# A change to a kernel

A Trainium2 kernel in raw Bass. Each change is traced through the code before it is run; then its result is given, and at the end why.

## The inputs

From the reference program:

~~~python
D_MODEL = 1024
BATCH = 1
SEQ = 512
DEPTH = 2
CHUNK = 64
N_MIXERS = 2
POOL_WINDOWS = (2, 4, 8, 16)
N_POOL_GROUPS = len(POOL_WINDOWS)
POOL_GROUP_DIM = D_MODEL // N_POOL_GROUPS
CONV_WIDTH = 3
D_FF = ((8 * D_MODEL // 3 + 255) // 256) * 256
N_SUB = 3
N_MOD = 3
RMS_EPS = 1e-6
N_POOL_LAYERS = (DEPTH + 1) // 2
N_CONV_LAYERS = DEPTH // 2
DEPTH_2 = 1
GRID_W = 64
CTX_LEN = 256
HEAD_DIM = 128
N_Q_HEADS = 8
N_KV_HEADS = 2
Q_PER_KV = N_Q_HEADS // N_KV_HEADS
Q_BLOCK = 128
ROPE_THETA = 10000.0
GLA_HEADS = 4
GLA_DK = D_MODEL // (2 * GLA_HEADS)
GLA_DV = D_MODEL // GLA_HEADS
GLA_GATE_RANK = 16
GLA_GATE_NORM = 16.0
GLA_CHUNK = 64
D_FF_2 = 4 * D_MODEL
EPS = 1e-6
IN_SIZES = (
    N_KV_HEADS * HEAD_DIM,
    N_KV_HEADS * HEAD_DIM,
    GLA_HEADS * GLA_DK,
    GLA_HEADS * GLA_DV,
    GLA_GATE_RANK,
    GLA_GATE_RANK,
    N_Q_HEADS * HEAD_DIM,
    GLA_HEADS * GLA_DK,
    GLA_HEADS * GLA_DV,
    D_MODEL,
    D_MODEL,
)
N_CTX_GROUPS = 6
def setup_inputs(seed=0):
    out = dict(first_inputs(seed))
    for name, value in second_inputs(seed + 1).items():
        if name != "x":
            out[name + "_2"] = value
    return out
def setup_inputs(seed=0):
    import zlib
    import numpy as np
    out = dict(_drawn_inputs(seed))
    spreads = {}
    factors = {'ctx_2': 3.956,
     'c_ctx_2': 3.236,
     'norm1_2': 8.0,
     'q_norm_2': 8.0,
     'k_norm_2': 8.0,
     'w_gk_fwd_2': 5.098,
     'b_gk_fwd_2': 22.434,
     'w_gk_bwd_2': 4.707,
     'b_gk_bwd_2': 21.472,
     'gla_norm_2': 23.188,
     'norm2_2': 16.267}
    for name, (base, spread) in spreads.items():
        noise = np.random.default_rng([zlib.crc32(name.encode()), seed]).standard_normal(out[name].shape)
        drawn = base * np.exp(spread * noise) if base else spread * noise
        out[name] = jnp.asarray(drawn.astype(out[name].dtype))
    for name, factor in factors.items():
        out[name] = (out[name] * factor).astype(out[name].dtype)
    return out
~~~

## The kernel

This version passes the check below. Parts that the changes do not touch are left out, as marked.

~~~python
from contextlib import ExitStack
import numpy as np
import concourse.bass as bass
from concourse import mybir
P = 128
D = 1024
KD = D // P
T = 512
TC = 256
TA = T + TC
F = 2816
FH = F // P // 2
EPS = 1e-6
POOL_WINDOWS = (2, 4, 8, 16)
CONV_WIDTH = 3
HD = 128
# ... lines 17 to 20 left out
DV = 256
RANK = 16
# ... lines 23 to 36 left out
VEC_COLS = {}
# ... lines 38 to 44 left out
N_GROUPS = 8
N_MODS = 24 * N_GROUPS
IN_UNITS = FH
# ... lines 48 to 50 left out
U_POOL = FFN_UNITS
# ... lines 52 to 56 left out
U_D = U_Q + NQ // 2
U_WO = U_D + 16
# ... lines 59 to 69 left out
def host_tables():
    ident = np.eye(P, dtype=np.float32)
    half = HD // 2
# ... lines 73 to 99 left out
class At:
    def __init__(self, base, i=None, stride=0):
        self.base, self.i, self.stride = base, i, stride
# ... lines 103 to 111 left out
    def half(self):
        return At(self.base // 2, self.i, self.stride // 2)
    @property
    def slot(self):
        return self.base % 2
def wait(eng, sem, at):
    assert at.base > 0 or at.i is None
    if at.base > 0:
        eng.wait_ge(sem, at.v)
def at(n):
    return At(n)
# ... lines 123 to 136 left out
def build(nc, ins, out):
    ctx_ = ExitStack()
    with ctx_:
        def sb(name, shape, dt=F32):
            return ctx_.enter_context(nc.sbuf_tensor(name, shape, dt))
        def psum(name, shape):
            return ctx_.enter_context(nc.psum_tensor(name, shape, F32))
        def sem(name):
            return ctx_.enter_context(nc.semaphore(name))
        W_RAW = [sb(f"w_raw{s}", [P, FULL]) for s in range(2)]
        W_BASE = nc.sbuf_base
        W_HI = [sb(f"w_hi{s}", [P, FULL], F32R) for s in range(2)]
        W_LO = [sb(f"w_lo{s}", [P, FULL], F32R) for s in range(2)]
        X = sb("x_res", [P, KD, T])
        H_HI = sb("h_hi", [P, KD, TA], F32R)
        H_LO = sb("h_lo", [P, KD, TA], F32R)
        IDENT = sb("ident", [P, P])
        ONES_D = sb("ones_d", [P, 2])
        ONES = sb("ones", [P, P])
        ONES_HD = sb("ones_hd", [P, 1])
        EPS_C = sb("eps_c", [P, 1])
        VECS = sb("vecs", [P, NVEC])
        MOD_SUMS = sb("mod_sums", [P, N_MODS + 16])
# ... lines 160 to 166 stand in the diff
        PAD = (W_BASE - nc.sbuf_base) % 512
        if PAD:
            sb("pad", [P, PAD // 4])
        FLEX = sb("flex", [P, FLEX_KB * 256])
        FLEX0 = nc.sbuf_base - FLEX_KB * 1024
        def view(name, kb, shape, dt=F32):
            return nc.alloc_sbuf_tensor_at(name, shape, dt, offset=FLEX0 + int(kb * 1024))
# ... lines 174 to 179 left out
        SA = [view(f"silu_a{s}", 68 + 2 * s, [P, T]) for s in range(2)]
        GT = [view(f"g_t{s}", 72 + 2 * s, [P, T]) for s in range(2)]
        NT = GT + SA
        ZT = [view(f"pool_z{n}", 16 + 4 * n, [P, 4, 2 * P]) for n in range(2)]
        POOL = view("pool_tab", 76, [P, len(POOL_WINDOWS), 2 * P + 16])
        U_T = [view(f"conv_u{s}", 32 + 3 * s, [P, T + 2]) for s in range(2)]
        C_T = [view(f"conv_c{s}", 38 + 2 * s, [P, T]) for s in range(2)]
# ... lines 187 to 193 stand in the diff
        W_GK = view("w_gk", 21.5, [P, 2, P])
        LRT = view("low_rank", 23, [P, TA])
        KQ = view("gla_kq", 26, [P, 2, TA])
        KT, QT = KQ[:, 0, :], KQ[:, 1, 0:T]
        V = view("gla_v", 32, [P, TA // P, DV])
        BB = view("gla_b", 38, [P, 2 * TA + 4])
# ... lines 200 to 202 left out
        SG = [view(f"gla_sg{n}", 44.25 + 2 * n, [P, T]) for n in range(2)]
# ... lines 204 to 237 left out
        STAT = sb("stat", [P, 64])
        PS = psum("ps", [P, 8 * T])
        BANK = [PS[:, b * T:(b + 1) * T] for b in range(8)]
# ... lines 241 to 245 left out
        evac_done = sem("evac_done")
# ... lines 247 to 252 left out
        ada_used = [sem(f"ada_used{h}") for h in range(2)]
        mod_read = sem("mod_read")
        mod_done = sem("mod_done")
# ... lines 256 to 263 left out
        sq_made = sem("sq_made")
        sq_summed = sem("sq_summed")
        ms_made = sem("ms_made")
        rt_made = sem("rt_made")
        rs_made = sem("rs_made")
        diag_made = sem("diag_made")
# ... lines 270 to 275 stand in the diff
        pool_out = sem("pool_out")
        pool_added = sem("pool_added")
# ... lines 278 to 281 left out
        cv_3 = sem("cv_3")
        cz_made = sem("cz_made")
# ... lines 284 to 290 stand in the diff
         k_rb, k_x, k_rot, k_cos, k_sin, k_made, vs_made, q_sq, q_rot, q_rt, q_rs, q_sc, q_cos,
         q_sin, q_made, k_hi_made, k_ready, q_sum, q_hi_made, sc_made, mx_made, nb_made, p_exp,
         p_rr, p_norm, p_t, pt_made, pv_made, at_made, a_hi_made, a_ready, sig_made, y_a, y_g,
# ... lines 294 to 300 stand in the diff
            k_diag k_rb k_x k_rot k_cos k_sin k_made vs_made q_sq q_rot q_rt q_rs q_sc q_cos
            q_sin q_made k_hi_made k_ready q_sum q_hi_made sc_made mx_made nb_made p_exp
# ... lines 303 to 306 left out
        def vec(name, n=0):
            return VECS[:, VEC_COLS[name][0] + n:VEC_COLS[name][0] + n + 1]
        def vecs(name, a, b):
            return VECS[:, VEC_COLS[name][0] + a:VEC_COLS[name][0] + b]
        SUMS = KD - 2
        FFN_GROUPS = [(1, 2), (3, 4), (5, 6), (7, 8)]
# ... lines 313 to 319 stand in the diff
            for n in range(4):
                sp.dma_start(X[:, 2 * n:2 * n + 2, :], ins["x"][:, 2 * n:2 * n + 2, :]).then_inc(in_landed[n], 16)
            def unit(u, kt, width, *src):
                wait(sp, lo_done, u - 1)
                dst = W_RAW[u.slot][:, 0:kt * width * len(src)]
                if len(src) == 2:
                    dst = dst.rearrange("p (k g m) -> p k g m", k=kt, g=2)
                    for g in range(2):
                        sp.dma_start(dst[:, :, g, :], src[g]).then_inc(landed[u.slot], 16)
                else:
                    dst = dst.rearrange("p (k m) -> p k m", k=kt)
# ... lines 331 to 360 left out
            each(sp, 4, 0, 0, lambda j: unit(
                j + (U_CONV + 8), KD, 2 * P, w_cin[:, :, 0, bass.ds(j.times(2 * P).v, 2 * P)]))
            each(sp, 4, 0, 2, lambda j: unit(
                j + (U_CONV + 12), KD, 2 * P, w_cout[:, :, bass.ds(j.times(2 * P).v, 2 * P)]))
            ffn(3)
# ... lines 366 to 372 stand in the diff
                for s in range(2):
                    hd, u = At(s - 2, i, 2), At(U_G + 3 * s - 6, i, 6)
# ... lines 375 to 377 left out
                    if s == 0:
                        sp.wait_ge(wgk_zero, 1)
                    head_cols = bass.ds(hd.times(DK).v, DK)
                    sp.wait_ge(pe_done, u.v)
                    sp.dma_start(W_GK[0:RANK, 0, :], ins["w_gk_fwd_2"][0][:, head_cols]).then_inc(wgk_landed, 16)
                    sp.dma_start(W_GK[RANK:2 * RANK, 1, :], ins["w_gk_bwd_2"][0][:, head_cols]).then_inc(wgk_landed, 16)
# ... lines 384 to 415 left out
        def _(pool):
# ... lines 417 to 420 left out
            nc.gpsimd.memset(EPS_C[:], EPS).then_inc(const_ready, 1)
            pool.wait_ge(first_used, 16)
            for n in range(2):
                pool.dma_start(COND[n + 1][:], ins["conds"][n + 1:n + 2, :].broadcast_to([P, D])).then_inc(cond_2_landed, 16)
            pool.dma_start(POOL[:], ins["t_pool"]).then_inc(pool_landed, 16)
            def ada(g, k):
                wait(pool, ada_used[0], k + 8 * (g - 1))
                pool.dma_start(ADA[0][:], ins["ada_t"][:, bass.ds((k + (24 * g - 8)).v, 1), :]).then_inc(ada_landed[0], 16)
                if g < N_GROUPS:
# ... lines 430 to 435 stand in the diff
            pool.wait_ge(evac_done, U_LR)
            nc.gpsimd.memset(W_GK[0:2 * RANK], 0.0).then_inc(wgk_zero, 1)
        @block.scalar
        def _(act):
            def split_hi(u):
                act.wait_ge(landed[u.slot], (u.half().times(32) + 32).v)
                wait(act, pe_done, u - 1)
                n = unit_size(u.base)
                nc.scalar.copy(W_HI[u.slot][:, 0:n], W_RAW[u.slot][:, 0:n]).then_inc(hi_done, 1)
            def squares(r, ready, tiles=range(KD)):
                for k in tiles:
# ... lines 447 to 455 stand in the diff
            def h_hi(r, g, ahead=None):
                for k in range(KD):
                    act.wait_ge(xr_made, KD * r + k + 1)
                    nc.scalar.activation(H_HI[:, k, 0:T], NT[k % 4][:], ACT.Identity,
                                         bias=MODS[:, 24 * g + k:24 * g + k + 1]).then_inc(h_hi_made, 1)
                    if ahead is not None and k == 3:
                        split_hi(at(ahead))
            def after_ffn(f):
                return lambda k: act.wait_ge(evac_done, U_FFN[f] + FFN_UNITS - OUT_UNITS + k + 1)
            def ffn(f):
                for half in range(2):
                    base = U_FFN[f] + half * (IN_UNITS + OUT_UNITS)
                    def in_unit(j):
                        u = j + base
                        if half or j.i is not None or j.base:
                            split_hi(u + 1)
                        act.wait_ge(pe_done, (u + 1).v)
                        wait(act, evac_done, u - 1)
                        nc.scalar.activation(SA[u.slot][:], BANK[2 * u.slot][:], ACT.Silu).then_inc(silu_made, 1)
                        if f == half == 0 and j.i is None and j.base == 1:
# ... lines 476 to 487 stand in the diff
            act.dma_start(VECS[:], ins["vecs"]).then_inc(vec_landed, 16)
# ... lines 489 to 491 left out
            squares(0, lambda k: act.wait_ge(in_landed[k // 2], 16))
            split_hi(at(0))
# ... lines 494 to 526 left out
            def cv_unit(j):
# ... lines 528 to 531 left out
                wait(act, evac_done, u - 1)
                nc.scalar.copy(C_T[u.slot][:], BANK[2 * u.slot][:]).then_inc(cv_c, 1)
            each(act, 8, 2, 0, cv_unit)
            each(act, 4, 0, 0, lambda j: split_hi(j + (U_CONV + 9)))
            each(act, 4, 0, 2, lambda j: split_hi(j + (U_CONV + 13)))
            squares(5, lambda k: act.wait_ge(evac_done, U_CONV + 12 + k // 2 + 1))
# ... lines 538 to 556 stand in the diff
                    e = EL[n % 2]
                    act.wait_ge(lv_d, (hd.times(len(LEVELS)) + (n + 1)).v)
                    nc.scalar.activation(e[:, 0, :], e[:, 0, :], ACT.Exp, scale=-1.0 / 16)
                    nc.scalar.activation(e[:, 1, :], e[:, 1, :], ACT.Exp, scale=1.0 / 16).then_inc(lv_e, 1)
            with act.Fori(0, GH_ // 2) as i:
                for s in range(2):
                    hd, u = At(s, i, 2), At(U_G + 3 * s, i, 6)
                    split_hi(u + 1)
                    for d in range(2):
                        zd = hd.times(2) + (d + 1)
                        bias = VECS[:, bass.ds((hd + VEC_COLS[("b_gk_fwd_2", "b_gk_bwd_2")[d]][0]).v, 1)]
                        act.wait_ge(z_made, zd.v)
# ... lines 569 to 603 left out
            with act.Fori(0, NKV) as kv:
                for ui in range(2):
# ... lines 606 to 617 left out
                    for m in range(2):
                        a = At(2 * ui + m, kv, 4)
                        def exp_p(c):
                            act.wait_ge(nb_made, (a.times(4) + (c + 1)).v)
                            nc.scalar.activation(PP[c % 2][:], WIDE[4 + 2 * (c % 2)], ACT.Exp, bias=STAT[:, 34 + c % 2:35 + c % 2],
                                                 scale=STAT[:, 16 + 4 * m + c:17 + 4 * m + c],
# ... lines 624 to 634 left out
            for k in range(KD):
                nc.scalar.copy(A_HI[:, k, :], AT_T[:, k, :]).then_inc(a_hi_made, 1)
            for k in range(KD):
                nc.scalar.copy(L_HI[:, k, :], O_T[:, k, :]).then_inc(a_hi_made, 1)
# ... lines 639 to 645 left out
                split_hi(u + 2)
            act.wait_ge(evac_done, U_WO)
# ... lines 648 to 656 stand in the diff
                    split_hi(u + 1)
                    act.wait_ge(pe_done, (u + 1).v)
                    act.wait_ge(evac_done, u.v)
                    for m in range(2):
                        nc.scalar.activation(SA[m][:], BANK[2 * u.slot + m][:], ACT.Relu).then_inc(relu_made, 1)
# ... lines 662 to 668 left out
        def _(dve):
# ... lines 670 to 692 left out
            def modulation(g):
# ... lines 694 to 700 left out
                add = nc.vector.tensor_tensor(MODS[:, a:b], MOD_SUMS[:, a:b], VECS[:, a:b], ALU.add)
                if g == 6:
                    add = nc.vector.tensor_tensor(MODS[:, N_MODS:N_MODS + 16], MOD_SUMS[:, N_MODS:N_MODS + 16],
# ... lines 704 to 714 left out
                if g < N_GROUPS:
                    gain = vecs("norm_g", 8 * g, 8 * g + 8) if g < 6 else vecs(("norm1_2", "norm2_2")[g - 6], 0, 8)
                    last = nc.vector.scalar_tensor_tensor(GAIN[:, 8 * g:8 * g + 8], MODS[:, 24 * g + 8:24 * g + 16], 1.0,
                                                          gain, ALU.add, ALU.mult)
                    if g == 6:
                        last = nc.vector.scalar_tensor_tensor(GAIN[:, 64:72], MODS[:, N_MODS + 8:N_MODS + 16], 1.0, gain, ALU.add, ALU.mult)
                last.then_inc(mod_done, 1)
            def square_sums(r, tiles=range(KD)):
                sq = SA if r == 7 else GT
                for k in tiles:
                    if k == 1:
                        dve.wait_ge(sq_made, KD * r + 2)
                        nc.vector.tensor_tensor(SSQ[:], sq[0][:], sq[1][:], ALU.add).then_inc(sq_summed, 1)
                    elif 2 <= k < KD - 1:
# ... lines 729 to 734 stand in the diff
                dve.wait_ge(rs_made, r + 1)
                if r == 0:
                    dve.wait_ge(tab_landed, 16)
                nc.vector.tensor_tensor(DIAG[:], IDENT[:].rearrange("p (c t) -> p c t", c=1).broadcast_to([P, 4, P]),
                                        RSTD4[:, 0:4].rearrange("p (c t) -> p c t", t=1).broadcast_to([P, 4, P]), ALU.mult).then_inc(diag_made, 1)
            def normed(r, k, dst, gain):
                if k == 0:
                    dve.wait_ge(rb_made, r + 1)
                nc.vector.scalar_tensor_tensor(dst, X[:, k, :], gain, BANK[5][:], ALU.mult, ALU.mult).then_inc(xr_made, 1)
            def norm_split(r, g, ahead=None, tiles=range(KD)):
                def lo(k):
# ... lines 746 to 754 stand in the diff
                    normed(r, k, NT[k % 4][:], GAIN[:, 8 * g + k:8 * g + k + 1])
                    if k >= 1:
                        lo(k - 1)
                    if ahead is not None and k == 5:
                        split_lo(at(ahead))
                lo(KD - 1)
# ... lines 761 to 764 left out
            def ffn(f):
                for half in range(2):
# ... lines 767 to 769 left out
                    def in_unit(j):
# ... lines 771 to 773 left out
                        if j.i is not None:
                            ada(g, j - 2)
                        dve.wait_ge(silu_made, (q + 1).v)
                        nc.vector.tensor_tensor(GT[u.slot][:], SA[u.slot][:], BANK[2 * u.slot + 1][:], ALU.mult).then_inc(evac_done, 1)
                        dve.wait_ge(evac_done, (u + 1).v)
                        tile = lambda b: b[:, bass.ds(j.v, 1), :].rearrange("p a t -> p (a t)")
# ... lines 780 to 785 stand in the diff
                        split_lo(u + 1)
                        if m.i is None and m.base == 0:
# ... lines 788 to 797 stand in the diff
                if n % 2 == 0:
                    dve.wait_ge(first_landed[n // 2], 16)
                mod_column(ADA_FIRST[n // 2][:, n % 2, :], 0, at(n)).then_inc(first_used, 1)
                if n % 2:
                    square_sums(0, (n // 2,))
            split_lo(at(0))
# ... lines 804 to 842 left out
            def b_unit(j):
# ... lines 844 to 846 left out
                for a in range(2):
# ... lines 848 to 858 left out
                    nc.vector.tensor_tensor(tile(Z_LO), GT[a][:], tile(Z_HI).bitcast(F32), ALU.subtract).then_inc(z_ready, 1)
            each(dve, 4, 0, 0, b_unit)
            def out_pair(j):
                u = j + (U_CONV + 12)
                split_lo(u + 1)
                if j.i is None and j.base == 3:
                    square_sums(5, range(6))
                dve.wait_ge(pe_done, (u + 1).v)
                for a in range(2):
                    last = add_branch(j.times(2) + a, BANK[2 * u.slot + a], 4)
                last.then_inc(evac_done, 1)
# ... lines 870 to 904 stand in the diff
            nc.vector.tensor_copy(LRT[0:2 * RANK, 0:T], BANK[2 * lb][0:2 * RANK, :])
            nc.vector.tensor_copy(LRT[0:2 * RANK, T:TA], BANK[4 + lb][0:2 * RANK, 0:TC]).then_inc(evac_done, 1)
            t2x = T2[:, 0:T].rearrange("p (c t) -> p c t", c=NC_)
            am = AM[:].rearrange("p (c t) -> p c t", c=NC_)
            def decays(hd, d):
                zd = hd.times(2) + (d + 1)
                b = B[d]
                bx = b[:, 0:T].rearrange("p (c t) -> p c t", c=NC_)
                dve.wait_ge(z_out, zd.v)
                nc.vector.scalar_tensor_tensor(T2[:], T1[:], -1.0, T1[:], ALU.mult, ALU.min).then_inc(z_min, 1)
                dve.wait_ge(z_ln, zd.v)
                nc.vector.scalar_tensor_tensor(T1[:], T1[:], 0.0, T2[:], ALU.min, ALU.subtract).then_inc(g_made, 1)
                dve.wait_ge(g_made, zd.v)
                if d == 0:
                    nc.vector.tensor_tensor_scan(b[:, 0:T], KEEP[:], T1[:, 0:T], 0.0, ALU.mult, ALU.add)
                    nc.vector.tensor_tensor_scan(b[:, T:TA], KEEP[:, 0:TC], T1[:, T:TA], 0.0, ALU.min, ALU.add).then_inc(b_made, 1)
# ... lines 921 to 1053 left out
            with dve.Fori(0, NKV) as kv:
                for ui in range(2):
# ... lines 1056 to 1080 left out
                    for m in range(2):
                        a = At(2 * ui + m, kv, 4)
                        def bias(c):
# ... lines 1084 to 1110 left out
            with dve.Fori(0, KD) as i:
# ... lines 1112 to 1121 left out
                nc.vector.tensor_tensor(y, y, SGB[1][:], ALU.add).then_inc(evac_done, 1)
            for k in range(KD):
                dve.wait_ge(y_hi_made, k + 1)
                nc.vector.tensor_tensor(H_LO[:, k, 0:T], Y[:, k, :], H_HI[:, k, 0:T].bitcast(F32), ALU.subtract).then_inc(y_ready, 1)
            def out_pair(j):
# ... lines 1127 to 1139 stand in the diff
                    split_lo(u + 1)
                    for m in range(2):
# ... lines 1142 to 1144 left out
                        mul = nc.vector.tensor_tensor(GT[m][:], SA[m][:], BANK[2 * u.slot + m], ALU.mult)
# ... lines 1146 to 1166 left out
        def _(pe):
            def products(u, kt, tiles, rhs_hi, rhs_lo, ready=None, banks=None, cols=T, bank_cols=0, first=True):
# ... lines 1169 to 1174 left out
                lo = W_LO[u.slot][:, 0:n].rearrange("p (k m) -> p k m", k=kt)
                for k in range(kt):
                    if ready:
                        ready(k)
                    for m in range(tiles):
                        dst = banks[m][:, bank_cols:bank_cols + cols]
# ... lines 1181 to 1183 left out
                        last = pe.matmul(dst, lo[:, k, c], rhs_hi(k), start=False, stop=(k == kt - 1))
# ... lines 1185 to 1187 left out
            def norm(r):
                pe.wait_ge(sq_summed, SUMS * (r + 1))
# ... lines 1190 to 1196 stand in the diff
                pe.wait_ge(diag_made, r + 1)
                pe.matmul(BANK[5][:], ONES[:], DIAG[:].rearrange("p c t -> p (c t)"), start=True, stop=True).then_inc(rb_made, 1)
            def ffn(f):
                for half in range(2):
                    base = U_FFN[f] + half * (IN_UNITS + OUT_UNITS)
                    q0 = (2 * f + half) * FH
                    pe.wait_ge(lo_done, base + 1)
                    if half == 0:
                        pe.wait_ge(h_ready, H_BASE[FFN_NORM[f]] + 1)
                    def in_unit(j):
                        ready = None
# ... lines 1208 to 1213 stand in the diff
                        products(m + (base + IN_UNITS), FH, 1, h_part(G_HI), h_part(G_LO), ready).then_inc(pe_done, 1)
                    each(pe, OUT_UNITS, 2, 2, out_unit)
            pe.wait_ge(const_ready, 3)
            norm(0)
            ffn(0)
            norm(1)
            pe.wait_ge(lo_done, U_POOL + 1)
            hi = W_HI[U_POOL % 2][:].rearrange("p (g k m) -> p g k m", g=4, k=2)
            lo = W_LO[U_POOL % 2][:].rearrange("p (g k m) -> p g k m", g=4, k=2)
            def by_token(gi):
                pe.wait_ge(h_ready, H_BASE[1] + 2 * gi + 2)
                if gi >= 2:
                    pe.wait_ge(zt_made, 2 * gi - 2)
                for c in range(NC_):
                    dst = BANK[2 * (gi % 2) + c // 2][:, 2 * P * (c % 2):2 * P * (c % 2 + 1)]
# ... lines 1229 to 1234 left out
            def pooled(gi):
# ... lines 1236 to 1240 left out
                for a in range(2):
                    dst, m = BANK[4 + 3 * a], slice(a * P, (a + 1) * P)
# ... lines 1243 to 1260 left out
            def cv_unit(j):
                ready = (lambda k: pe.wait_ge(h_ready, H_BASE[4] + k + 1)) if j.base == 0 else None
                products(j + U_CONV, KD, 2, h_part(H_HI), h_part(H_LO), ready).then_inc(pe_done, 1)
            each(pe, 8, 2, 0, cv_unit)
            each(pe, 4, 0, 0, lambda j: products(j + (U_CONV + 8), KD, 2, h_part(H_HI), h_part(H_LO)).then_inc(pe_done, 1))
            def out_pair(j):
                ready = (lambda k: pe.wait_ge(z_ready, k + 1)) if j.base == 0 else None
                products(j + (U_CONV + 12), KD, 2, h_part(Z_HI), h_part(Z_LO), ready).then_inc(pe_done, 1)
# ... lines 1269 to 1285 stand in the diff
                return pe.matmul(dst, a_lo, b_hi, start=False, stop=last)
            def ctx_products(u, cols, width, dst):
                hi = W_HI[u.slot][:, 0:KD * width].rearrange("p (k m) -> p k m", k=KD)
                lo = W_LO[u.slot][:, 0:KD * width].rearrange("p (k m) -> p k m", k=KD)
                for k in range(KD):
                    last = exact(dst, hi[:, k, cols], lo[:, k, cols], H_HI[:, k, T:TA], H_LO[:, k, T:TA], k == 0, k == KD - 1)
                return last
            def token_products(u, banks):
                pe.wait_ge(lo_done, (u + 1).v)
                wait(pe, evac_done, u - 1)
                hi = W_HI[u.slot][:].rearrange("p (k m) -> p k m", k=KD)
                lo = W_LO[u.slot][:].rearrange("p (k m) -> p k m", k=KD)
                for t in range(TA // P):
                    dst = banks[t // 2][:, DV * (t % 2):DV * (t % 2 + 1)]
                    for k in range(KD):
                        last = exact(dst, H_HI[:, k, t * P:(t + 1) * P], H_LO[:, k, t * P:(t + 1) * P], hi[:, k, :], lo[:, k, :], k == 0, k == KD - 1)
                return last
            u = at(U_LR)
            r = slice(0, 2 * RANK)
            pe.wait_ge(lo_done, U_LR + 1)
# ... lines 1306 to 1313 stand in the diff
                for s in range(2):
                    hd, u = At(s, i, 2), At(U_G + 3 * s, i, 6)
                    pa, pb = 2 * (s % 2), 2 * ((s + 1) % 2)
                    products(u, KD, 2, h_part(H_HI), h_part(H_LO))
                    ctx_products(u, slice(0, P), 2 * P, BANK[4 + pa // 2][:, 0:TC]).then_inc(pe_done, 1)
                    def gate_z(d):
                        for a, b in ((0, T), (T, TA)):
                            last = pe.matmul(PS[:, 6 * T + a:6 * T + b], W_GK[0:2 * RANK, d, :], LRT[0:2 * RANK, a:b], start=True, stop=True)
                        last.then_inc(z_made, 1)
# ... lines 1323 to 1359 left out
                    for e in range(2):
                        ee = slice(e * P, (e + 1) * P)
                        for c in range(NC_):
                            cc = slice(c * CH, (c + 1) * CH)
                            dst = BANK[pb + e][:, cc]
# ... lines 1365 to 1388 left out
            for h in range(NKV):
                for t in range(6):
                    dst = BANK[6 + h][:, t * P:(t + 1) * P] if t < 4 else BANK[0][:, TC * h + (t - 4) * P:TC * h + (t - 3) * P]
# ... lines 1392 to 1447 left out
            with pe.Fori(0, KD) as i:
# ... lines 1449 to 1454 left out
                lo = W_LO[u.slot][:].rearrange("p (k m) -> p k m", k=KD)
                for m, (x_hi, x_lo) in enumerate(((A_HI, A_LO), (L_HI, L_LO))):
                    mm = slice(m * P, (m + 1) * P)
                    for k in range(KD):
                        pe.wait_ge(a_ready, KD * m + k + 1)
                        last = exact(BANK[2 + m], hi[:, k, mm], lo[:, k, mm], x_hi[:, k, :], x_lo[:, k, :], k == 0, k == KD - 1)
                last.then_inc(pe_done, 1)
            def out_pair(j):
# ... lines 1463 to 1472 stand in the diff
                    products(q.times(8) + (U_MLP + 4 + j), KD, 2, h_part(G_HI), h_part(G_LO), ready).then_inc(pe_done, 1)
            with pe.Fori(0, 3) as i:
                quarter(At(0, i, 1))
            quarter(at(3))
# ... lines 1477 to 1501 left out
~~~

## The check

Each version is built for the chip and then run in the instruction-level simulator with its race detector on. The run must end, and the outputs must be finite and agree with the reference within bounds. A version can fail by a data race, a semaphore race, a deadlock, NaN or inf, wrong values, a read of memory that it has not written, or a refusal by the build. The simulator fills memory that was never written with NaN and refuses most reads of bytes that still belong to an earlier tile.

## Change 1, to the kernel above

~~~diff
--- before.py
+++ after.py
@@ -160,7 +160,7 @@
         MODS = sb("mods", [P, N_MODS + 16])
         GAIN = sb("gain", [P, 9 * KD])
         GATE = sb("gate", [P, 8 * KD])
-        RSTD4 = sb("rstd4", [P, 12])
+        RSTD4 = sb("rstd4", [P, 32])
         DIAG = sb("diag", [P, 4, P])
         SSQ = sb("ssq", [P, T])
         FLEX_KB = 86
@@ -187,7 +187,12 @@
         CV = view("conv_out", 16, [P, KD, T])
         Z_HI = view("z_hi", 0, [P, KD, T], F32R)
         Z_LO = view("z_lo", 16, [P, KD, T], F32R)
-        C_X = view("ctx_t", 8, [P, KD, TC])
+        C_X = view("ctx_t", 48, [P, KD, TC])
+        C_SQ = [view(f"ctx_sq{n}", 76 + n, [P, TC]) for n in range(4)]
+        C_N = [view(f"ctx_n{n}", 80 + n, [P, TC]) for n in range(4)]
+        C_SUM = view("ctx_sum", 56, [P, TC])
+        SSQ_2 = view("final_ssq", 84, [P, T])
+        DIAG_2 = view("final_diag", 76, [P, 4, P])
         O_T = view("gla_out", 0, [P, KD, T])
         MASKS = view("masks", 16, [P, len(LEVELS), P], I32)
         KEEP = view("keep", 19.5, [P, T])
@@ -270,6 +275,13 @@
         rb_made = sem("rb_made")
         xr_made = sem("xr_made")
         h_hi_made = sem("h_hi_made")
+        sq2_made = sem("sq2_made")
+        sq2_summed = sem("sq2_summed")
+        fin_made = sem("fin_made")
+        diag2_made = sem("diag2_made")
+        rb2_made = sem("rb2_made")
+        x_made = sem("x_made")
+        gain_made = sem("gain_made")
         h_ready = sem("h_ready")
         pool_mm = sem("pool_mm")
         zt_made = sem("zt_made")
@@ -284,7 +296,7 @@
         z_hi_made = sem("z_hi_made")
         z_ready = sem("z_ready")
         (c_landed, csq_made, csq_summed, cms_made, crt_made, crs_made, cdiag_made,
-         crb_made, cxr_made, ch_made, tab2_landed, wgk_zero, wgk_landed, z_made, z_out, z_min,
+         crb_made, cxr_made, tab2_landed, wgk_zero, wgk_landed, z_made, z_out, z_min,
          z_exp, z_ln, g_made, b_made, kd_arg, kd_e, eb_made, kd_made, qb_made, kdt_t, kdt_made,
          sp_made, st_made, lv_d, lv_e, lv_k, lv_mm, lv_cp, dg_mm, dg_made, o_mm, o_cp, o_sq, o_ms,
          o_rt, o_rs, o_diag, o_rb, o_xr, o_done, tab3_landed, k_raw, k_sq, k_ms, k_rt, k_rs, k_diag,
@@ -294,7 +306,7 @@
          y_hi_made, y_ready, relu_made, m_hi_made, m_ready) = (
          sem(n) for n in """
             c_landed csq_made csq_summed cms_made crt_made crs_made
-            cdiag_made crb_made cxr_made ch_made tab2_landed wgk_zero wgk_landed z_made
+            cdiag_made crb_made cxr_made tab2_landed wgk_zero wgk_landed z_made
             z_out z_min z_exp z_ln g_made b_made kd_arg kd_e eb_made kd_made qb_made kdt_t
             kdt_made sp_made st_made lv_d lv_e lv_k lv_mm lv_cp dg_mm dg_made o_mm o_cp o_sq
             o_ms o_rt o_rs o_diag o_rb o_xr o_done tab3_landed k_raw k_sq k_ms k_rt k_rs
@@ -313,7 +325,8 @@
         FFN_NORM = [0, 2, 3, 5]
         FFN_NEXT = [1, 3, 4, 6]
         EARLY = {OUT_UNITS - 2: range(5), OUT_UNITS - 1: (5, 6)}
-        H_BASE = {0: 0, 1: 8, 2: 16, 3: 24, 4: 32, 5: 40, 7: 48, 8: 64}
+        H_BASE = {0: 0, 1: 8, 2: 16, 3: 24, 4: 32, 5: 40, 6: 56, 7: 64}
+        H_CTX = 48
         block = ctx_.enter_context(nc.Block())
         @block.sync
         def _(sp):
@@ -366,7 +379,6 @@
             w2 = ins["w_in_2"][0].rearrange("(k p) m -> p k m", p=P)
             unit(at(U_LR), KD, 2 * RANK, w2[:, :, C_LR:C_LR + 2 * RANK])
             sp.wait_ge(evac_done, U_LR)
-            sp.dma_start(C_X[:], ins["ctx_2"]).then_inc(c_landed, 16)
             sp.dma_start(MASKS[:], ins["t_masks"]).then_inc(tab2_landed, 16)
             sp.dma_start(KEEP[:], ins["t_keep"]).then_inc(tab2_landed, 16)
             with sp.Fori(1, GH_ // 2 + 1) as i:
@@ -430,6 +442,9 @@
                     wait(pool, ada_used[1], k + 8 * (g - 1))
                     pool.dma_start(ADA[1][:], ins["ada_t"][:, bass.ds((k.times(2) + 24 * g).v, 2), :]).then_inc(ada_landed[1], 16)
             for g in range(1, N_GROUPS + 1):
+                if g == N_GROUPS:
+                    pool.wait_ge(ada_used[1], 8 * (N_GROUPS - 1))
+                    pool.dma_start(C_X[:], ins["ctx_2"]).then_inc(c_landed, 16)
                 ada(g, at(0))
                 with pool.Fori(0, 7) as i:
                     ada(g, At(1, i, 1))
@@ -447,9 +462,27 @@
                     ready(k)
                     if k >= 2:
                         act.wait_ge(sq_summed, SUMS * r + max(k - 2, 1))
-                    nc.scalar.activation((SA if r == 7 else GT)[k % 2][:], X[:, k, :], ACT.Square).then_inc(sq_made, 1)
+                    nc.scalar.activation(GT[k % 2][:], X[:, k, :], ACT.Square).then_inc(sq_made, 1)
                 if KD - 1 in tiles:
-                    nc.scalar.activation(RSTD4[:, 8:9], EPS_C[:], ACT.Sqrt)
+                    nc.scalar.activation(RSTD4[:, 16:17], EPS_C[:], ACT.Sqrt)
+            def final_squares(ready, tiles):
+                for k in tiles:
+                    ready(k)
+                    if k >= 2:
+                        act.wait_ge(sq2_summed, max(k - 2, 1))
+                    nc.scalar.activation(SA[k % 2][:], X[:, k, :], ACT.Square, scale=vec("final_g", k)).then_inc(sq2_made, 1)
+            def ctx_squares():
+                act.wait_ge(c_landed, 16)
+                for k in range(KD):
+                    wait(act, csq_summed, at(k - 3))
+                    nc.scalar.activation(C_SQ[k % 4][:], C_X[:, k, :], ACT.Square).then_inc(csq_made, 1)
+            def ctx_root():
+                act.wait_ge(cms_made, 1)
+                nc.scalar.activation(STAT[:, 0:2], BANK[7][:, 0:2], ACT.Sqrt, bias=EPS_C[:]).then_inc(crt_made, 1)
+            def ctx_h_hi(tiles):
+                for k in tiles:
+                    act.wait_ge(cxr_made, k + 1)
+                    nc.scalar.activation(H_HI[:, k, T:TA], C_N[k % 4][:], ACT.Identity, bias=MODS[:, N_MODS + k:N_MODS + k + 1]).then_inc(h_hi_made, 1)
             def root(r):
                 act.wait_ge(ms_made, r + 1)
                 nc.scalar.activation(RSTD4[:, 4:8], BANK[6][:, 0:4], ACT.Sqrt, bias=EPS_C[:]).then_inc(rt_made, 1)
@@ -476,12 +509,22 @@
                             act.wait_ge(cond_2_landed, 32)
                             for n in range(2):
                                 nc.scalar.activation(COND[n + 1][:], COND[n + 1][:], ACT.Silu).then_inc(cond_ready, 1)
+                        if f == 3 and half and j.i is None and j.base == 0:
+                            ctx_squares()
+                        if f == 3 and half and j.i is None and j.base == 1:
+                            ctx_root()
                     def out_unit(m):
                         split_hi(m + (base + IN_UNITS + 1))
+                        if f == 3 and half and m.i is None and m.base < 2:
+                            ctx_h_hi(range(4 * m.base, 4 * m.base + 4))
                         if half and m.i is None and m.base >= OUT_UNITS - 2:
                             squares(FFN_NEXT[f], after_ffn(f), EARLY[m.base])
+                            if f == 3:
+                                final_squares(after_ffn(f), EARLY[m.base])
                     each(act, IN_UNITS, 2, 1, in_unit)
                     each(act, OUT_UNITS, 2, 2, out_unit)
+                if f == 3:
+                    final_squares(after_ffn(f), (KD - 1,))
                 squares(FFN_NEXT[f], after_ffn(f), (KD - 1,))
             act.dma_start(COND[0][:], ins["conds"][0:1, :].broadcast_to([P, D])).then_inc(cond_landed, 16)
             act.dma_start(IDENT[:], ins["t_ident"]).then_inc(tab_landed, 16)
@@ -538,19 +581,11 @@
             root(5)
             h_hi(5, 5, U_FFN[3] + 1)
             ffn(3)
-            root(6)
-            squares(7, lambda k: act.wait_ge(xr_made, KD * 6 + k + 1))
-            root(7)
-            h_hi(7, 6)
-            act.wait_ge(c_landed, 16)
-            for k in range(KD):
-                wait(act, csq_summed, at(k - 1))
-                nc.scalar.activation(SG[k % 2][:, 0:TC], C_X[:, k, :], ACT.Square).then_inc(csq_made, 1)
-            act.wait_ge(cms_made, 1)
-            nc.scalar.activation(STAT[:, 0:2], BANK[7][:, 0:2], ACT.Sqrt, bias=EPS_C[:]).then_inc(crt_made, 1)
-            for k in range(KD):
-                act.wait_ge(ch_made, k + 1)
-                nc.scalar.copy(H_HI[:, k, T:TA], SG[k % 2][:, 0:TC]).then_inc(h_hi_made, 1)
+            act.wait_ge(ms_made, 7)
+            nc.scalar.activation(RSTD4[:, 8:12], BANK[6][:, 0:4], ACT.Sqrt, bias=EPS_C[:])
+            act.wait_ge(fin_made, 2)
+            nc.scalar.activation(RSTD4[:, 12:16], RSTD4[:, 24:28], ACT.Sqrt).then_inc(rt_made, 1)
+            h_hi(6, 6)
             split_hi(at(U_LR + 1))
             def gla_levels(hd):
                 for n in range(len(LEVELS)):
@@ -648,9 +683,9 @@
             for k in range(KD):
                 nc.scalar.copy(H_HI[:, k, 0:T], Y[:, k, :]).then_inc(y_hi_made, 1)
             each(act, 4, 0, 2, lambda j: split_hi(j + (U_WO + 1)))
-            squares(8, lambda k: act.wait_ge(evac_done, U_WO + k // 2 + 1))
-            root(8)
-            h_hi(8, 7)
+            squares(7, lambda k: act.wait_ge(evac_done, U_WO + k // 2 + 1))
+            root(7)
+            h_hi(7, 7)
             def quarter(q, last=False):
                 for j in range(4):
                     u = q.times(8) + (U_MLP + j)
@@ -729,6 +764,43 @@
                         dve.wait_ge(sq_made, KD * r + k + 1)
                         dve.wait_ge(sq_summed, SUMS * r + k - 1)
                         nc.vector.tensor_tensor(SSQ[:], SSQ[:], sq[k % 2][:], ALU.add).then_inc(sq_summed, 1)
+            def final_sums(tiles):
+                for k in tiles:
+                    if k == 1:
+                        dve.wait_ge(sq2_made, 2)
+                        nc.vector.tensor_tensor(SSQ_2[:], SA[0][:], SA[1][:], ALU.add).then_inc(sq2_summed, 1)
+                    elif 2 <= k < KD - 1:
+                        dve.wait_ge(sq2_made, k + 1)
+                        dve.wait_ge(sq2_summed, k - 1)
+                        nc.vector.tensor_tensor(SSQ_2[:], SSQ_2[:], SA[k % 2][:], ALU.add).then_inc(sq2_summed, 1)
+            def ctx_sums():
+                for k in range(KD):
+                    dve.wait_ge(csq_made, k + 1)
+                    if k == 0:
+                        nc.vector.tensor_copy(C_SUM[:], C_SQ[0][:]).then_inc(csq_summed, 1)
+                    else:
+                        dve.wait_ge(csq_summed, k)
+                        nc.vector.tensor_tensor(C_SUM[:], C_SUM[:], C_SQ[k % 4][:], ALU.add).then_inc(csq_summed, 1)
+            def ctx_diag():
+                dve.wait_ge(crt_made, 1)
+                nc.vector.reciprocal(STAT[:, 2:4], STAT[:, 0:2]).then_inc(crs_made, 1)
+                dve.wait_ge(crs_made, 1)
+                for c in range(2):
+                    nc.vector.tensor_scalar(DIAG[:, c, :], IDENT[:], STAT[:, 2 + c:3 + c], None, ALU.mult).then_inc(cdiag_made, 1)
+            def ctx_split(tiles):
+                def lo(k):
+                    dve.wait_ge(h_hi_made, H_CTX + k + 1)
+                    nc.vector.scalar_tensor_tensor(H_LO[:, k, T:TA], C_N[k % 4][:], MODS[:, N_MODS + k:N_MODS + k + 1],
+                                                   H_HI[:, k, T:TA].bitcast(F32), ALU.add, ALU.subtract).then_inc(h_ready, 1)
+                dve.wait_ge(crb_made, 1)
+                for k in tiles:
+                    if k >= 4:
+                        dve.wait_ge(h_ready, H_CTX + k - 3)
+                    nc.vector.scalar_tensor_tensor(C_N[k % 4][:], C_X[:, k, :], GAIN[:, 64 + k:65 + k], BANK[4][:, 0:TC],
+                                                   ALU.mult, ALU.mult).then_inc(cxr_made, 1)
+                    if k > tiles[0]:
+                        lo(k - 1)
+                lo(tiles[-1])
             def rstd_diag(r):
                 dve.wait_ge(rt_made, r + 1)
                 nc.vector.reciprocal(RSTD4[:, 0:4], RSTD4[:, 4:8]).then_inc(rs_made, 1)
@@ -746,9 +818,10 @@
                     dve.wait_ge(h_hi_made, H_BASE[r] + k + 1)
                     nc.vector.scalar_tensor_tensor(H_LO[:, k, 0:T], NT[k % 4][:], MODS[:, 24 * g + k:24 * g + k + 1],
                                                    H_HI[:, k, 0:T].bitcast(F32), ALU.add, ALU.subtract).then_inc(h_ready, 1)
-                square_sums(r, tiles)
-                rstd_diag(r)
-                dve.wait_ge(mod_done, g + 1)
+                if r != 6:
+                    square_sums(r, tiles)
+                    rstd_diag(r)
+                    dve.wait_ge(mod_done, g + 1)
                 for k in range(KD):
                     if k >= 4:
                         dve.wait_ge(h_ready, H_BASE[r] + k - 3)
@@ -780,6 +853,10 @@
                         nc.vector.tensor_copy(tile(G_HI), GT[u.slot][:]).then_inc(g_hi_made, 1)
                         dve.wait_ge(g_hi_made, (q + 1).v)
                         nc.vector.tensor_tensor(tile(G_LO), GT[u.slot][:], tile(G_HI).bitcast(F32), ALU.subtract).then_inc(g_ready, 1)
+                        if f == 3 and half and j.i is None and j.base == 0:
+                            ctx_sums()
+                        if f == 3 and half and j.i is None and j.base == 1:
+                            ctx_diag()
                     each(dve, IN_UNITS, 2, 1, in_unit)
                     def out_unit(m):
                         u = m + (base + IN_UNITS)
@@ -788,10 +865,14 @@
                             modulation(g)
                         if half and m.i is None and m.base >= OUT_UNITS - 2:
                             square_sums(FFN_NEXT[f], EARLY[m.base])
+                            if f == 3:
+                                final_sums(EARLY[m.base])
                         dve.wait_ge(pe_done, (u + 1).v)
                         if m.i is None and m.base == 0:
                             dve.wait_ge(mod_done, g + 1)
                         add_branch(m, BANK[2 * u.slot], FFN_NORM[f]).then_inc(evac_done, 1)
+                        if f == 3 and half and m.i is None and m.base < 2:
+                            ctx_split(range(4 * m.base, 4 * m.base + 4))
                     each(dve, OUT_UNITS, 2, 2, out_unit)
             dve.wait_ge(cond_ready, 1)
             for n in range(16):
@@ -870,35 +951,23 @@
             each(dve, 4, 0, 2, out_pair)
             norm_split(5, 5, U_FFN[3] + 1, (6, 7))
             ffn(3)
-            rstd_diag(6)
+            nc.vector.tensor_tensor(GAIN[:, 48:56], GAIN[:, 48:56], vecs("final_g", 0, 8), ALU.mult).then_inc(gain_made, 1)
+            dve.wait_ge(ms_made, 7)
+            nc.vector.tensor_scalar(RSTD4[:, 20:24], BANK[6][:, 0:4], EPS, EPS * EPS, ALU.mult, ALU.add).then_inc(fin_made, 1)
+            dve.wait_ge(fin_made, 1)
+            nc.vector.tensor_tensor(RSTD4[:, 24:28], BANK[6][:, 4:8], RSTD4[:, 20:24], ALU.add).then_inc(fin_made, 1)
+            dve.wait_ge(rt_made, 7)
+            nc.vector.reciprocal(RSTD4[:, 0:8], RSTD4[:, 8:16]).then_inc(rs_made, 1)
+            dve.wait_ge(rs_made, 7)
+            diagonals = lambda c: (IDENT[:].rearrange("p (c t) -> p c t", c=1).broadcast_to([P, 4, P]),
+                                   RSTD4[:, c:c + 4].rearrange("p (c t) -> p c t", t=1).broadcast_to([P, 4, P]), ALU.mult)
+            nc.vector.tensor_tensor(DIAG[:], *diagonals(4)).then_inc(diag_made, 1)
+            nc.vector.tensor_tensor(DIAG_2[:], *diagonals(0)).then_inc(diag2_made, 1)
+            dve.wait_ge(gain_made, 1)
+            norm_split(6, 6)
+            dve.wait_ge(rb2_made, 1)
             for k in range(KD):
-                normed(6, k, X[:, k, :], vec("final_g", k))
-            norm_split(7, 6)
-            for k in range(KD):
-                dve.wait_ge(csq_made, k + 1)
-                if k == 0:
-                    nc.vector.tensor_copy(SSQ[:, 0:TC], SG[0][:, 0:TC]).then_inc(csq_summed, 1)
-                else:
-                    dve.wait_ge(csq_summed, k)
-                    nc.vector.tensor_tensor(SSQ[:, 0:TC], SSQ[:, 0:TC], SG[k % 2][:, 0:TC], ALU.add).then_inc(csq_summed, 1)
-            dve.wait_ge(crt_made, 1)
-            nc.vector.reciprocal(STAT[:, 2:4], STAT[:, 0:2]).then_inc(crs_made, 1)
-            dve.wait_ge(crs_made, 1)
-            for c in range(2):
-                nc.vector.tensor_scalar(DIAG[:, c, :], IDENT[:], STAT[:, 2 + c:3 + c], None, ALU.mult).then_inc(cdiag_made, 1)
-            dve.wait_ge(crb_made, 1)
-            def ctx_lo(k):
-                dve.wait_ge(h_hi_made, H_BASE[7] + KD + k + 1)
-                nc.vector.tensor_tensor(H_LO[:, k, T:TA], SG[k % 2][:, 0:TC], H_HI[:, k, T:TA].bitcast(F32),
-                                        ALU.subtract).then_inc(h_ready, 1)
-            for k in range(KD):
-                nc.vector.tensor_tensor(GT[k % 2][:, 0:TC], C_X[:, k, :], BANK[6][:, 0:TC], ALU.mult).then_inc(cxr_made, 1)
-                dve.wait_ge(cxr_made, k + 1)
-                nc.vector.tensor_scalar(SG[k % 2][:, 0:TC], GT[k % 2][:, 0:TC], GAIN[:, 64 + k:65 + k],
-                                        MODS[:, 192 + k:193 + k], ALU.mult, ALU.add).then_inc(ch_made, 1)
-                if k >= 1:
-                    ctx_lo(k - 1)
-            ctx_lo(KD - 1)
+                nc.vector.scalar_tensor_tensor(X[:, k, :], X[:, k, :], vec("final_g", k), BANK[6][:], ALU.mult, ALU.mult).then_inc(x_made, 1)
             split_lo(at(U_LR + 1))
             dve.wait_ge(pe_done, U_LR + 1)
             lb = U_LR % 2
@@ -1127,13 +1196,13 @@
                 u = j + U_WO
                 split_lo(u + 1)
                 if j.i is None and j.base == 3:
-                    square_sums(8, range(6))
+                    square_sums(7, range(6))
                 dve.wait_ge(pe_done, (u + 1).v)
                 for a in range(2):
                     last = add_branch(j.times(2) + a, BANK[2 * u.slot + a], 6)
                 last.then_inc(evac_done, 1)
             each(dve, 4, 0, 2, out_pair)
-            norm_split(8, 7, None, (6, 7))
+            norm_split(7, 7, None, (6, 7))
             def quarter(q, last_one=False):
                 for j in range(4):
                     u = q.times(8) + (U_MLP + j)
@@ -1190,7 +1259,7 @@
                 for c in range(4):
                     pe.matmul(BANK[6][:, c:c + 1], SSQ[:, c * P:(c + 1) * P], ONES_D[:, 0:1], start=(c == 0), stop=False)
                 pe.wait_ge(sq_made, KD * (r + 1))
-                sq = (SA if r == 7 else GT)[(KD - 1) % 2]
+                sq = GT[(KD - 1) % 2]
                 for c in range(4):
                     last = pe.matmul(BANK[6][:, c:c + 1], sq[:, c * P:(c + 1) * P], ONES_D[:, 0:1], start=False, stop=(c == 3))
                 last.then_inc(ms_made, 1)
@@ -1208,6 +1277,16 @@
                         if half == 0 and j.base == 0 :
                             ready = lambda k: pe.wait_ge(h_ready, H_BASE[FFN_NORM[f]] + k + 1)
                         products(j + base, KD, 2, h_part(H_HI), h_part(H_LO), ready).then_inc(pe_done, 1)
+                        if f == 3 and half and j.i is None and j.base == 1:
+                            pe.wait_ge(csq_summed, KD)
+                            for c in range(2):
+                                last = pe.matmul(BANK[7][:, c:c + 1], C_SUM[:, c * P:(c + 1) * P], ONES_D[:, 0:1], start=True, stop=True)
+                            last.then_inc(cms_made, 1)
+                        if f == 3 and half and j.i is None and j.base == IN_UNITS - 1:
+                            pe.wait_ge(cdiag_made, 2)
+                            for c in range(2):
+                                last = pe.matmul(BANK[4][:, c * P:(c + 1) * P], ONES[:], DIAG[:, c, :], start=True, stop=True)
+                            last.then_inc(crb_made, 1)
                     each(pe, IN_UNITS, 2, 1, in_unit)
                     def out_unit(m):
                         ready = (lambda k: pe.wait_ge(g_ready, q0 + k + 1)) if m.base == 0 else None
@@ -1269,17 +1348,21 @@
             each(pe, 4, 0, 2, out_pair)
             norm(5)
             ffn(3)
-            norm(6)
-            norm(7)
-            pe.wait_ge(csq_summed, KD)
-            for c in range(2):
-                last = pe.matmul(BANK[7][:, c:c + 1], SSQ[:, c * P:(c + 1) * P], ONES_D[:, 0:1], start=True, stop=True)
-            last.then_inc(cms_made, 1)
-            pe.wait_ge(cdiag_made, 2)
-            for c in range(2):
-                last = pe.matmul(BANK[6][:, c * P:(c + 1) * P], ONES[:], DIAG[:, c, :], start=True, stop=True)
-            last.then_inc(crb_made, 1)
-            pe.wait_ge(h_ready, H_BASE[7] + 2 * KD)
+            pe.wait_ge(sq_summed, SUMS * 7)
+            pe.wait_ge(sq2_summed, SUMS)
+            for n, ssq in enumerate((SSQ, SSQ_2)):
+                for c in range(4):
+                    pe.matmul(BANK[6][:, 4 * n + c:4 * n + c + 1], ssq[:, c * P:(c + 1) * P], ONES_D[:, 0:1], start=(n == 0 and c == 0), stop=False)
+            pe.wait_ge(sq2_made, KD)
+            pe.wait_ge(sq_made, KD * 7)
+            for n, sq in ((1, SA[1]), (0, GT[1])):
+                for c in range(4):
+                    last = pe.matmul(BANK[6][:, 4 * n + c:4 * n + c + 1], sq[:, c * P:(c + 1) * P], ONES_D[:, 0:1], start=False, stop=(n == 0 and c == 3))
+            last.then_inc(ms_made, 1)
+            pe.wait_ge(diag_made, 7)
+            pe.matmul(BANK[5][:], ONES[:], DIAG[:].rearrange("p c t -> p (c t)"), start=True, stop=True).then_inc(rb_made, 1)
+            pe.wait_ge(diag2_made, 1)
+            pe.matmul(BANK[6][:], ONES[:], DIAG_2[:].rearrange("p c t -> p (c t)"), start=True, stop=True).then_inc(rb2_made, 1)
             def exact(dst, a_hi, a_lo, b_hi, b_lo, first, last):
                 pe.matmul(dst, a_hi, b_hi, start=first, stop=False)
                 pe.matmul(dst, a_hi, b_lo, start=False, stop=False)
@@ -1306,8 +1389,9 @@
             pe.wait_ge(evac_done, U_LR)
             hi = W_HI[u.slot][:, 0:KD * 2 * RANK].rearrange("p (k m) -> p k m", k=KD)
             lo = W_LO[u.slot][:, 0:KD * 2 * RANK].rearrange("p (k m) -> p k m", k=KD)
-            for dst, a, b in ((BANK[2 * u.slot][r, :], 0, T), (BANK[4 + u.slot][r, 0:TC], T, TA)):
+            for dst, a, b in ((BANK[4 + u.slot][r, 0:TC], T, TA), (BANK[2 * u.slot][r, :], 0, T)):
                 for k in range(KD):
+                    pe.wait_ge(h_ready, H_BASE[6] + k + 1 if a == 0 else H_CTX + KD)
                     last = exact(dst, hi[:, k, :], lo[:, k, :], H_HI[:, k, a:b], H_LO[:, k, a:b], k == 0, k == KD - 1)
             last.then_inc(pe_done, 1)
             with pe.Fori(0, GH_ // 2) as i:
@@ -1463,10 +1547,10 @@
                 ready = (lambda k: pe.wait_ge(y_ready, k + 1)) if j.base == 0 else None
                 products(j + U_WO, KD, 2, h_part(H_HI), h_part(H_LO), ready).then_inc(pe_done, 1)
             each(pe, 4, 0, 2, out_pair)
-            norm(8)
+            norm(7)
             def quarter(q):
                 for j in range(4):
-                    ready = (lambda k: pe.wait_ge(h_ready, H_BASE[8] + k + 1)) if j == 0 else None
+                    ready = (lambda k: pe.wait_ge(h_ready, H_BASE[7] + k + 1)) if j == 0 else None
                     products(q.times(8) + (U_MLP + j), KD, 2, h_part(H_HI), h_part(H_LO), ready).then_inc(pe_done, 1)
                 for j in range(4):
                     ready = (lambda k: pe.wait_ge(m_ready, (q.times(8) + (k + 1)).v)) if j == 0 else None
~~~

### Trace

1. The diff, hunk by hunk.
- RSTD4 grows from 12 to 32 columns.
- C_X moves to FLEX 48. C_SQ, C_N, C_SUM, SSQ_2 and DIAG_2 are new views at 76–80, 80–84, 56, 84 and 76.
- New semaphores appear (sq2_made, sq2_summed, fin_made, diag2_made, rb2_made, x_made, gain_made) and ch_made goes.
- H_BASE is renumbered and H_CTX = 48 is added.
- The C_X load moves from sp to pool, before the last `ada` group.
- ACT: `squares` always uses GT, the scratch column becomes 16, and `final_squares`, `ctx_squares`, `ctx_root` and `ctx_h_hi` are added inside `ffn(3)`. The tail takes two roots and calls `h_hi(6, 6)`; later `squares(8)`, `root(8)` and `h_hi(8, 7)` become 7.
- DVE: matching `final_sums`, `ctx_sums`, `ctx_diag` and `ctx_split`; `norm_split` skips its statistics for r = 6; a new tail; later `square_sums(8)` and `norm_split(8)` become 7.
- PE: `norm` reads GT only; context statistics enter `ffn(3)`; the tail sums two squares into BANK[6]; `U_LR` products swap order; `norm(8)` becomes `norm(7)`.

2. Growth is small: RSTD4 gains 80 bytes per partition, and the last new view ends at 84 + 2 = 86 KB, exactly FLEX_KB. DIAG_2 at 76–78 overlays POOL and C_SQ[0], C_SQ[1]. C_SQ is read by `ctx_sums` on DVE, which precedes DIAG_2's write on the same engine with semaphore waits between them. No overflow.

3. Is the fused statistic right? With m the mean of x² and m2 the mean of (g·x)², the double norm needs 1/sqrt(m2 + EPS·m + EPS²). `RSTD4[:, 20:24]` holds EPS·m + EPS², and 24:28 adds `BANK[6][:, 4:8]`. ACT puts its root in 12:16, and the reciprocal of 8:16 lands in 0:8, so `diagonals(4)` is the combined one and `diagonals(0)` the plain one. GAIN 48:56 is multiplied by final_g before `norm_split(6, 6)`. The algebra holds.

4. Do the semaphores count? SUMS = 6. For r = 6, sq_summed runs from 36 to 42 = SUMS·7 and sq_made reaches 56. rt_made and rs_made each gain one for r = 6 and reach 7; `root(7)` makes 8. h_hi_made: norm 5 takes it 40 to 48, the context 48 to 56, norm 6 56 to 64, norm 7 64 to 72. H_BASE agrees.

5. Can the context interleave hang? At j = 0 ACT squares tiles 0 to 3 freely; tile 4 waits csq_summed 2. DVE reaches `ctx_sums` after its j = 0 evacuation and adds one per tile up to 8. PE's j = 1 waits csq_summed 8 after its products, then gives cms_made; ACT's `ctx_root` and DVE's `ctx_diag` follow; PE at j = 10 waits cdiag_made 2. At out unit 0 ACT has already done its split when it waits cxr_made 1, and DVE gives that after its own evacuation. For k = 4 DVE waits h_ready 49, made by `lo(0)`. No cycle appears.

6. BANK[6] in the tail: `start=(n == 0 and c == 0)` clears the bank's bits once, so columns 1–7 overwrite and the second round adds. Each SSQ is complete before PE reads it. The later whole-bank write waits diag2_made, which follows both readers. Before that, ACT's root of `BANK[6][:, 0:4]` and DVE's `tensor_scalar` of the same columns both wait only for ms_made 7. The Trainium skill's PSUM page says ScalarE and VectorE reads of one bank and quadrant at once collide, reads against reads included. Nothing orders these two, so a bank conflict is possible if they overlap and if the check counts read pairs. This stays open as a weaker finding.

7. Do NT writes in `norm_split(6, 6)` meet the square buffers? `normed` waits rb_made 7, which PE gives after reading GT[1] and SA[1] in queue order. The other tiles were read by DVE itself, and PE waits `sq_summed` 42 and `sq2_summed` 6 before it gives `rb_made` 7. That closes.

8. Now the renumbered norm 7, after W_O. ACT `squares(7, ...)` runs `nc.scalar.activation(GT[k % 2][:], X[:, k, :], ACT.Square)`, so squares land in GT. PE takes the last tile from `sq = GT[(KD - 1) % 2]`. DVE runs `square_sums(7, range(6))`, then tiles (6, 7) through `norm_split(7, 7, None, (6, 7))`. Its body begins `sq = SA if r == 7 else GT`. Is that line changed? The neighbouring hunks are `-648,9 +683,9` and `-729,6 +764,43`, both offset by 35, and no hunk lies between them. The line stands as printed.

9. So for r = 7 DVE sums SA. k = 1 waits sq_made 58 and writes SSQ = SA[0] + SA[1]. k = 2 adds SA[0], k = 3 adds SA[1], and so on to k = 6. SSQ ends as SA[0] + SA[1] + SA[0] + SA[1] + SA[0] + SA[1] + SA[0]: four SA[0] and three SA[1]. None of the squares of x tiles 0–6 enters it. Waits are met by count, so nothing hangs.

10. What is in SA? Its bytes are FLEX 68–72. They were last seen as NT[2] and NT[3], the normalised tiles 6 and 7 of `norm_split(6, 6)`, unless an attention or gating view in the left-out lines overlays them. If no such view does, the bytes were last written through SA itself (NT is GT + SA), so a refused read does not follow; if one does, the simulator may refuse the read as one of another tile's bytes. SA is not written by ACT during norm 7; its next ACT write, Relu in `quarter`, waits pe_done, which depends on h_ready after DVE's reads. No race on SA shows in the printed lines.

11. Step 9 as arithmetic: tiles k = 2..6 add SA[0], SA[1], SA[0], SA[1], SA[0] to the initial pair; four and three is correct. PE then forms (sum over partitions of SSQ + the square of tile 7) / D per token. NT values are signed, and norm1_2 is scaled by 8, so per-token sums of signed entries swing both ways, while the only positive part is one eighth of the real mean square. Among 512 tokens many would go below −EPS. `root(7)` takes Sqrt of that, and a negative argument gives NaN. If an overlaying view instead wrote the bytes last, the simulator would refuse the read, since the bytes still belong to that view.

12. Weighing. The stale `SA if r == 7` in `square_sums` is certain on every schedule: norm 7's mean square is built from the wrong buffer. The most likely first sign is NaN from the square root of a negative sum; finite wrong values or a refused read come next, depending on left-out views. The unordered ACT and DVE reads of BANK[6] come earlier in time but are only possible. The forecast is a failure by NaN.

Verdict before the run: it produces NaN or inf (chance of passing: 4 in 100).

### Result

The version failed with a data race.

~~~text
PsumBankConflict: PSUM bank conflict (core 0): Activation READ(ps) and the earlier DVE READ(ps) both use PSUM bank 6, partitions 0-31, and nothing orders them: the earlier instruction is DVE instruction #992 and engine Activation is only synchronized with DVE instructions through #990.
Prior Instruction I-5730 : DVE TensorScalarPtr wait:S[ms_made]>=7 out=[dt.float32@rstd4_set+20:[[32, 128], [1, 4]]] in=[dt.float32@ps_set+3072:[[4096, 128], [1, 4]], 0.000001, 0.000000000001] op0=AluOpType.mult reverse0=False op1=AluOpType.add reverse1=False apply_transpose=False is_tensor_scalar_addr=False is_scalar_tensor_tensor=False is_tensor_tensor_scan=False negate_second_output=False  update:S[fin_made]++1
Current Instruction I-2761 : ACT Activation wait:S[ms_made]>=7 out=[dt.float32@rstd4_set+8:[[32, 128], [1, 4]]] in=[dt.float32@ps_set+3072:[[4096, 128], [1, 4]], dt.float32@eps_c_set:[[1, 128], [1, 1]], 1, 0] func=ActivationFunctionType.Sqrt 
~~~

## Trying a fix

Step 6 found this: the Activation `Sqrt` into `RSTD4[:, 8:12]` and the earlier DVE `tensor_scalar` both read bank 6 after only `ms_made` 7. ACT needs `fin_made` 2 before its first root. Step 9's `SA` and the reordered `U_LR` context product need mending too.

~~~diff
--- before.py
+++ after.py
@@ -583,6 +583,6 @@
             ffn(3)
             act.wait_ge(ms_made, 7)
+            act.wait_ge(fin_made, 2)
             nc.scalar.activation(RSTD4[:, 8:12], BANK[6][:, 0:4], ACT.Sqrt, bias=EPS_C[:])
-            act.wait_ge(fin_made, 2)
             nc.scalar.activation(RSTD4[:, 12:16], RSTD4[:, 24:28], ACT.Sqrt).then_inc(rt_made, 1)
             h_hi(6, 6)
@@ -756,5 +756,5 @@
                 last.then_inc(mod_done, 1)
             def square_sums(r, tiles=range(KD)):
-                sq = SA if r == 7 else GT
+                sq = GT
                 for k in tiles:
                     if k == 1:
@@ -1390,5 +1390,5 @@
             hi = W_HI[u.slot][:, 0:KD * 2 * RANK].rearrange("p (k m) -> p k m", k=KD)
             lo = W_LO[u.slot][:, 0:KD * 2 * RANK].rearrange("p (k m) -> p k m", k=KD)
-            for dst, a, b in ((BANK[4 + u.slot][r, 0:TC], T, TA), (BANK[2 * u.slot][r, :], 0, T)):
+            for dst, a, b in ((BANK[2 * u.slot][r, :], 0, T), (BANK[4 + u.slot][r, 0:TC], T, TA)):
                 for k in range(KD):
                     pe.wait_ge(h_ready, H_BASE[6] + k + 1 if a == 0 else H_CTX + KD)
~~~

`fin_made` 2 follows both DVE reads of bank 6 and needs nothing from ACT, so no cycle forms. Norm 7 sums the `GT` squares that ACT writes. `U_LR` is likely odd, so its context product uses BANK[5], which `normed` reads; placed second, it follows `h_ready` 64 and all those reads. No count or space changes. The main risk is a clash of the new FLEX views with left-out ones. Chance of passing: 82 in 100.

The patched version passed the check.

The run confirms the order on bank 6; it was not made on a chip. No run tested the `sq = GT` and `U_LR` hunks alone. The try says flatly that the `U_LR` context product needs mending, but that holds only if the slot is odd, and the odd slot is a guess at left-out lines, as the try's own "likely" admits. The patch cures the fault. It gives up two overlaps: ACT's first root beside DVE's two reads, and the change's early context product.

## Why change 1 failed

The rule is on the Trainium skill's PSUM page: two engines may not touch one bank and partition quadrant unordered, reads against reads included. A shared wait on the producer gives no such order.

In the kernel before the change, DVE waits `rt_made, r + 1` and then reads RSTD4, so it does not read the statistics from bank 6.

The early `U_LR` product may break the same rule in a second place: a PE write needs order after the other engine's last read of that bank and quadrant. Its `H_CTX + KD` is 56, a count already reached inside `ffn(3)`, before the `normed` reads of BANK[5]. Whether it writes that bank rests on the slot of `U_LR`.

A chip would be harmed whenever ACT's and DVE's reads overlap: the page measured ScalarE read against VectorE read raising PSUM_COLLISION, with mostly wrong data. How often they overlap here was not run.

The trace in hindsight. Step 6 found the exact pair, then left it open "if the check counts read pairs", although the page it cites says they collide and the check runs with its race detector on. Step 12 then called it "only possible". The check needs only missing order, so the pair had to rank first; it also comes long before norm 7.

Steps 8 and 9 are sound: `sq = SA if r == 7 else GT` is a real second fault, since ACT now squares norm 7 into GT. The patched version has `sq = GT` and lacks it. Its effect in the failing version was not run.

Step 11 is too sure of NaN. Step 10 had admitted that left-out views might overlay SA, so the sign of its contents was never established.

Step 1 lists the swapped `U_LR` products, but no step asks which reads of BANK[4] or BANK[5] the context product must follow.

Step 5 miscounts one wait: in `wait(act, csq_summed, at(k - 3))` tile 4 waits for csq_summed 1, not 2. Its conclusion that no cycle appears does not depend on this.

To carry over. When a change lets a second engine read or write a PSUM bank and partition quadrant that another engine uses, look for a semaphore that orders the two engines' accesses. A shared wait on the producer orders neither against the other, and a read pair counts as a conflict.
